# A change to a kernel

A Trainium2 kernel in raw Bass. Each change is traced through the code before it is run; then its result is given, and at the end why.

## The inputs

From the reference program:

~~~python
D_MODEL = 1024
BATCH = 1
SEQ = 256
DEPTH = 1
DEC_BATCH = 1
DEC_SEQ = 1024
PAST_LEN = 128
D_MIX = D_MODEL
POOL_WIDTH = D_MIX // 2
POOL_WINDOWS = (2, 4, 8, 16)
POOL_GROUP = POOL_WIDTH // len(POOL_WINDOWS)
MLSTM_WIDTH = D_MIX - POOL_WIDTH
MLSTM_HEADS = 4
MLSTM_HEAD_DIM = MLSTM_WIDTH // MLSTM_HEADS
CHUNK = 128
N_GATE_COLS = 4 * MLSTM_HEADS
OFF_POOL = 0
OFF_Q = OFF_POOL + POOL_WIDTH
OFF_K = OFF_Q + MLSTM_WIDTH
OFF_V = OFF_K + MLSTM_WIDTH
OFF_O = OFF_V + MLSTM_WIDTH
OFF_G = OFF_O + MLSTM_WIDTH
P_IN = OFF_G + N_GATE_COLS
N_GROUPS = 4
EXPERTS_PER_GROUP = 8
N_EXPERTS = N_GROUPS * EXPERTS_PER_GROUP
TOP_K_INNER = 2
D_EXPERT = D_MODEL // 2
MOE_BLOCK = 128
EPS = 1e-6
kernel_name = "hymba_pool_mlstm_hmoe_encoder"
_drawn_inputs = setup_inputs
def setup_inputs(seed: int = 0) -> dict:
    key = jax.random.key(seed)
    ks = jax.random.split(key, 20)
    f32 = jnp.float32
    nrm = lambda k, shape, s: jax.random.normal(k, shape, f32) * s
    H = MLSTM_HEADS
    i_bias = nrm(ks[6], (DEPTH, 2 * H), 0.1)
    f_bias = jnp.tile(jnp.linspace(3.0, 6.0, H, dtype=f32), 2)[None, :] + nrm(ks[7], (DEPTH, 2 * H), 0.1)
    return {
        "x_prompt": nrm(ks[0], (BATCH, SEQ, D_MODEL), 1.0),
        "x_sample": nrm(ks[1], (DEC_BATCH, DEC_SEQ, D_MODEL), 1.0),
        "norm1_g": 1.0 + nrm(ks[2], (DEPTH, D_MODEL), 0.05),
        "w_in": nrm(ks[3], (DEPTH, D_MODEL, P_IN), D_MODEL ** -0.5),
        "pool_w": nrm(ks[4], (DEPTH, len(POOL_WINDOWS), POOL_GROUP, POOL_GROUP), POOL_GROUP ** -0.5),
        "pool_scale": 1.0 + nrm(ks[5], (DEPTH, POOL_WIDTH), 0.1),
        "gate_b": jnp.concatenate([i_bias, f_bias], axis=-1),
        "head_norm_g": 1.0 + nrm(ks[8], (DEPTH, MLSTM_WIDTH), 0.05),
        "w_out": nrm(ks[9], (DEPTH, D_MIX, D_MODEL), D_MIX ** -0.5),
        "norm2_g": 1.0 + nrm(ks[10], (DEPTH, D_MODEL), 0.05),
        "router_group_w": nrm(ks[11], (DEPTH, D_MODEL, N_GROUPS), D_MODEL ** -0.5),
        "router_group_b": nrm(ks[12], (DEPTH, N_GROUPS), 0.01),
        "router_expert_w": nrm(ks[13], (DEPTH, D_MODEL, N_GROUPS, EXPERTS_PER_GROUP), D_MODEL ** -0.5),
        "router_expert_b": nrm(ks[14], (DEPTH, N_GROUPS, EXPERTS_PER_GROUP), 0.01),
        "expert_w_gate": nrm(ks[15], (DEPTH, N_EXPERTS, D_MODEL, D_EXPERT), D_MODEL ** -0.5),
        "expert_w_up": nrm(ks[16], (DEPTH, N_EXPERTS, D_MODEL, D_EXPERT), D_MODEL ** -0.5),
        "expert_w_down": nrm(ks[17], (DEPTH, N_EXPERTS, D_EXPERT, D_MODEL), D_EXPERT ** -0.5),
        "final_norm_g": 1.0 + nrm(ks[18], (D_MODEL,), 0.05),
    }
def setup_inputs(seed=0):
    import zlib
    import numpy as np
    out = dict(_drawn_inputs(seed))
    spreads = {}
    factors = {'router_group_b': 3.399, 'router_expert_b': 3.554}
    for name, (base, spread) in spreads.items():
        noise = np.random.default_rng([zlib.crc32(name.encode()), seed]).standard_normal(out[name].shape)
        drawn = base * np.exp(spread * noise) if base else spread * noise
        out[name] = __import__('jax').numpy.asarray(drawn.astype(out[name].dtype))
    for name, factor in factors.items():
        out[name] = (out[name] * factor).astype(out[name].dtype)
    return out
~~~

## The kernel

This version passes the check below. Parts that the changes do not touch are left out, as marked.

~~~python
from contextlib import ExitStack
import numpy as np
import concourse.bass as bass
from concourse import mybir
F32 = mybir.dt.float32
F32R = mybir.dt.float32r
BF16 = mybir.dt.bfloat16
I32 = mybir.dt.int32
ALU = mybir.AluOpType
ACT = mybir.ActivationFunctionType
AX = mybir.AxisListType
P = 128
KB = 1024
EPS = 1e-6
MASKED = -1e30
def build(nc, x_prompt, x_sample, norm1_g, w_in, pool_w, pool_scale, gate_b, head_norm_g, w_out,
# ... lines 17 to 20 left out
    T = S0 + S1
    NT = T // P
    C0 = S0 // P
    KD = D // P
    NG = pool_w.shape[1]
    WINDOWS = (2, 4, 8, 16)
    H = head_norm_g.shape[1] // P
# ... lines 28 to 30 left out
    E = GR * EPG
    F = expert_w_gate.shape[3]
    KF = F // P
    NL = GR + E
    CAP = T
    SEGS = [(0, 512), (512, 512), (1024, 256)]
    assert (NT, KD, NG, H, KF, E) == (10, 8, 4, 4, 4, 32) and D == 1024
    xn2_dram = nc.dram_tensor("xn2_scratch", (T, D), F32).ap()
    y_dram = nc.dram_tensor("expert_rows", (2 * T + P, D), F32).ap()
# ... lines 40 to 45 stand in the diff
    top = [base]
    def at(name, off, shape, dt):
        return nc.alloc_sbuf_tensor_at(name, shape, dt, offset=off)
    def const(name, shape, dt=F32):
        size = int(np.prod(shape[1:])) * (2 if dt == BF16 else 4)
        off = top[0]
# ... lines 52 to 59 stand in the diff
    edge = const("edge", [P, NG, 16])
    wpool = const("wpool", [P, NG, P])
# ... lines 62 to 72 left out
    cols = const("cols", [P, NT, 3, 8])
    decay = const("decay", [P, 8, NT])
# ... lines 75 to 83 stand in the diff
    mlast = const("mlast", [64, NT])
    rgs = const("rgs", [P, NT, GR])
# ... lines 86 to 90 left out
    X0 = R0
    xT_hi = at("xT_hi", X0, [P, KD, T], F32R)
    xT_lo = at("xT_lo", X0 + 40 * KB, [P, KD, T], F32R)
    W0 = X0 + 80 * KB
# ... lines 95 to 97 left out
    Q0 = W0 + 40 * KB
    qT = at("qT", Q0, [P, H, T], F32)
    kT = at("kT", Q0 + 20 * KB, [P, H, T], F32)
# ... lines 101 to 111 left out
    g_i, g_f, g_e, g_b, g_m = (at(n, A0 + 5 * KB * i, [64, T], F32)
                               for i, n in enumerate(("g_i", "g_f", "g_e", "g_b", "g_m")))
    V0 = Q0 + 40 * KB + 4 * NT * H * (P + 1)
    ev = at("ev", V0, [P, 4, 512], F32)
    END = V0 + 8 * KB
    assert END <= nc.sbuf_usable_end, (END, nc.sbuf_usable_end, R0)
# ... lines 118 to 130 stand in the diff
        c_off[0] += (int(np.prod(shape[1:])) * 4 + 31) // 32 * 32
        return at(name, off, shape, dt)
# ... lines 133 to 144 left out
        off = m_off[0]
# ... lines 146 to 165 left out
    f_y = at("f_y", X0 + 4 * KB, [P, NT, 2, D], F32)
    f_sq = at("f_sq", X0 + (4 + 8 * NT) * KB, [P, D], F32)
    psum = nc.alloc_psum_tensor("psum", [P, 8, 512], F32)
# ... lines 169 to 171 left out
    with ctx:
        ctx.enter_context(nc.allow_non_contiguous_dma(reason="one word to a partition"))
        def sem(name):
            return ctx.enter_context(nc.semaphore(name))
# ... lines 176 to 178 left out
        ev_out = [sem(f"ev_out{i}") for i in range(4)]
        small_done, first_load = sem("small_done"), sem("first_load")
        pool_step, consts_done, bias_zero, edges_done, gate_slot_zero = (
            sem(n) for n in ("pool_step", "consts_done", "bias_zero", "edges_done", "gate_slot_zero"))
        sq_done, root_done, xn_done, xt_ready, xhi_done, xlo_done = (
            sem(n) for n in ("sq_done", "root_done", "xn_done", "xt_ready", "xhi_done", "xlo_done"))
# ... lines 185 to 195 stand in the diff
        g2_in = sem("g2_in")
        xc_in = [sem(f"xc_in{i}") for i in range(2)]
        hsum_done, hss_done, hroot_done, hrecip_done, hn_done, hT_ready, mixf_done, mixhi_done, mixlo_done = (
            sem(n) for n in ("hsum_done", "hss_done", "hroot_done", "hrecip_done", "hn_done", "hT_ready", "mixf_done",
                             "mixhi_done", "mixlo_done"))
        out_ready, x1_done, x1root_done, xn2_done, xn2T_ready, xn2T_done, logits_ready, logits_taken = (
            sem(n) for n in ("out_ready", "x1_done", "x1root_done", "xn2_done", "xn2T_ready", "xn2T_done", "logits_ready",
# ... lines 203 to 211 stand in the diff
        ehi_done, elo_done, piece_used, rows_ready_m, gx_zero, ext_ready, exhi_done, exlo_done = (
            sem(n) for n in ("ehi_done", "elo_done", "piece_used", "rows_ready_m", "gx_zero",
                             "ext_ready", "exhi_done", "exlo_done"))
        sg_done, h_ready, ht_ready, hthi_done, htlo_done, y_left, y_right, row_picked, row_placed = (
# ... lines 216 to 222 stand in the diff
        block = ctx.enter_context(nc.Block())
        U, G, U_LAST, O, K, Q, VV = 0, NG - 1, NG, NG + 1, NG + 1 + H, NG + 1 + 2 * H, NG + 1 + 3 * H
        NSL = VV + H
# ... lines 226 to 232 stand in the diff
        proj += [("g", G, s) for s in range(NS)]
        proj += [("u", U + c, s) for s in range(1, NS) for c in range(NG - 1)]
        for first, count, kind in ((U_LAST, 1, "u"), (O, H, "o"), (K, H, "k"), (Q, H, "q")):
# ... lines 236 to 239 left out
        NPROJ = len(proj)
# ... lines 241 to 244 left out
        def act_results(n):
            return sum(kind in "ukq" for kind, _, _ in proj[:n])
# ... lines 247 to 258 left out
        ring = []
        for n, (kind, m, s) in enumerate(proj):
# ... lines 261 to 265 left out
        def chunk_of(step, back):
            if not back:
                return step
            return C0 - 1 - step if step < C0 else NT - 1 - (step - C0)
        NU = 4 * NT
# ... lines 271 to 280 stand in the diff
            if not isinstance(value, int) or value >= 1:
                eng.wait_ge(s, value)
# ... lines 283 to 298 left out
        def _(sp):
# ... lines 300 to 328 left out
            for d in range(2):
                for kind in range(2):
                    c = kind * 2 * H + d * H
                    sp.dma_start(gbias[32 * d:32 * d + H, kind:kind + 1],
# ... lines 333 to 349 stand in the diff
                sp.dma_start(mixf[:, i % 2, 0:NG, :], pooled_dram[:, t * P:(t + 1) * P]
                             .rearrange("(g p) n -> p g n", p=P)).then_inc(c_in[i % 2], 16)
# ... lines 352 to 394 left out
            last = 2 * n_half - 1
            for c in range(4):
                down_in(last_piece(last, c), last, c)
            for b in range(2):
                sp.wait_ge(y_out[b], 16 * n_half)
# ... lines 400 to 406 stand in the diff
            sp.wait_ge(f_out, 16 * NT)
        @block.gpsimd
        def _(pool):
# ... lines 410 to 418 left out
            pool.affine_select(out=ident[:, :], in_=ident[:, :], compare_op=ALU.not_equal, fill=1.0, base=0,
                               pattern=[[-1, P]], channel_multiplier=1).then_inc(consts_done, 1)
            for t in range(3, NT):
                x_in_tile(t)
                if t == 5:
                    pool.wait_ge(wlo_done, G - 1)
# ... lines 425 to 439 stand in the diff
                for j in range(w // 2):
                    pool.memset(edge[:, g, j:j + 1], w / (j + w // 2)).then_inc(edges_done, 1)
                for j in range(w // 2 - 1):
                    pool.memset(edge[:, g, 15 - j:16 - j], w / (j + 1 + w // 2)).then_inc(edges_done, 1)
            pool.iota(rowval[:, :, :], pattern=[[T, 2], [P, NT]], base=0, channel_multiplier=1).then_inc(consts_done, 1)
            pool.iota(sentinel[:, :], pattern=[[0, E * CAP // 80 // P], [1, P]], base=2 * T,
# ... lines 446 to 452 stand in the diff
            for i, (kind, c, s) in enumerate(ring):
                a, n = SEGS[s]
                dram = ogate_dram if kind == "o" else pooled_dram
# ... lines 456 to 461 stand in the diff
            def entries_out(i):
                pool.wait_ge(slots_done, i + 1)
# ... lines 464 to 515 left out
        def _(pe):
            def product3(out, a, b, start, stop):
                (a_hi, a_lo), (b_hi, b_lo) = a, b
# ... lines 519 to 526 stand in the diff
                pe.wait_ge(xn_done, t + 1)
# ... lines 528 to 553 left out
            for n, (kind, m, s) in enumerate(proj):
# ... lines 555 to 566 left out
                if kind == "o" and n + 1 < NPROJ and proj[n + 1][0] == "k":
                    pe.wait_ge(ev_full, place["a", NG - 1, 2] + 1)
                    pe.wait_ge(rows_ready, 1)
                    for c in range(NT):
                        for kind, row in enumerate((g_m, g_i, g_b)):
                            o = (c % 3) * 108 + kind * 36
                            last = pe.transpose(psum[:, 4 + c // 3, o:o + 36], row[0:36, c * P:(c + 1) * P],
                                                ident[0:36, 0:36])
                    last.then_inc(turned, 1)
                    for r in range(2 * H):
# ... lines 577 to 584 stand in the diff
                for k in range(KD):
                    tok = slice(t * P, (t + 1) * P)
# ... lines 587 to 636 stand in the diff
                if i >= 1:
                    pe.wait_ge(mixf_done, i)
                for k in range(H):
                    last = pe.transpose(psum[:, 4, k * P:(k + 1) * P], h_fb[:, 0, order[i], k * P:(k + 1) * P],
# ... lines 641 to 754 left out
        def _(act):
            steps = [0]
            def link(ins):
                steps[0] += 1
                ins.then_inc(act_step, 1)
                act.wait_ge(act_step, steps[0])
# ... lines 761 to 765 left out
            def x_part(t):
                act.wait_ge(xt_ready, t + 1)
                b = 4 + 2 * (t % 2)
                for half in range(2):
                    ins = act.activation(xT_hi[:, 4 * half:4 * half + 4, t * P:(t + 1) * P],
                                         psum[:, b + half, :].rearrange("p (k n) -> p k n", k=4), ACT.Copy)
                ins.then_inc(xhi_done, 1)
# ... lines 773 to 778 stand in the diff
                src = psum[:, n % 4, 0:length]
                if kind != "g":
                    act.wait_ge(proj_ready, n + 1)
# ... lines 782 to 788 left out
                elif kind == "o":
                    i = place["o", m - O, s]
                    ring_slot(i)
                    act.activation(ev[:, i % 4, 0:length], src, ACT.Sigmoid).then_inc(ev_full, 1)
# ... lines 793 to 802 stand in the diff
                for m2 in parts_after.get(n, ()):
# ... lines 804 to 834 left out
                    w_part(t - 3)
# ... lines 836 to 863 stand in the diff
                for h in range(H):
                    ins = act.activation(h_fb[:, 1, t, h * P:(h + 1) * P], h_fb[:, 0, t, h * P:(h + 1) * P],
# ... lines 866 to 868 left out
            for n in range(NU):
                step, pair, d, ck = unit(n)
# ... lines 871 to 892 stand in the diff
                    act.activation(wo_hi[:, i, :], w_st[:, i % 2, :, :].rearrange("p k n -> p (k n)"),
                                   ACT.Copy).then_inc(wohi_done, 1)
# ... lines 895 to 1019 left out
        def _(dve):
            steps = [0]
            def link(ins):
                steps[0] += 1
                ins.then_inc(dve_step, 1)
                dve.wait_ge(dve_step, steps[0])
# ... lines 1026 to 1079 left out
            def by_direction(fn):
                fn(slice(0, 32), slice(0, T), slice(0, T))
                ins = None
                for a, b in ((0, S0), (S0, T)):
                    rev = slice(b - 1, a - 1 if a else None, -1)
                    ins = fn(slice(32, 64), slice(a, b), rev)
                return ins
# ... lines 1087 to 1115 left out
            def gate_rows_stabilised():
# ... lines 1117 to 1125 left out
                m_end = ends(g_m)
                for a, b in ((0, C0), (C0, NT)):
# ... lines 1128 to 1140 stand in the diff
                link(dve.tensor_tensor(chunked(g_f), chunked(g_e), per_chunk(mlast), ALU.subtract))
                link(turn(g_m, g_e))
# ... lines 1143 to 1145 left out
                dve.tensor_tensor(mlast[:, :], mprev[:, :], mlast[:, :], ALU.subtract).then_inc(rows_ready, 1)
            for n, (kind, m, s) in enumerate(proj):
                if kind == "g":
# ... lines 1149 to 1158 stand in the diff
                    dve.wait_ge(gates_took, 3)
                    dve.scalar_tensor_tensor(out=g_e[:, :], in0=g_f[:, :], scalar=-1.0, in1=g_f[:, :],
                                             op0=ALU.mult, op1=ALU.min).then_inc(g_abs, 1)
                    gate_rows()
                if n + 1 == last_use[NG - 2]:
                    gate_rows_stabilised()
                if n + 1 == last_use[U_LAST]:
# ... lines 1166 to 1217 stand in the diff
                    dve.tensor_tensor(wo_lo[:, i, :], w_st[:, i % 2, :, :].rearrange("p k n -> p (k n)"),
                                      wo_hi[:, i, :].bitcast(F32), ALU.subtract).then_inc(wolo_done, 1)
# ... lines 1220 to 1399 left out
            for c in range(4):
                lo_part(last_piece(last_i, c))
                if c == 0:
# ... lines 1403 to 1409 stand in the diff
                                         in1=x1[:, t, :], op0=ALU.mult, op1=ALU.add).then_inc(f_sum, 1)
# ... lines 1411 to 1441 left out
~~~

## The check

Each version is built for the chip and then run in the instruction-level simulator with its race detector on. The run must end, and the outputs must be finite and agree with the reference within bounds. A version can fail by a data race, a semaphore race, a deadlock, NaN or inf, wrong values, a read of memory that it has not written, or a refusal by the build. The simulator fills memory that was never written with NaN and refuses most reads of bytes that still belong to an earlier tile.

## Change 1, to the kernel above

~~~diff
--- before.py
+++ after.py
@@ -40,6 +40,9 @@
     list_dram = nc.dram_tensor("row_lists", (CAP * E, 1), I32).ap()
     pooled_dram = nc.dram_tensor("pooledT", (PW, T), F32).ap()
     ogate_dram = nc.dram_tensor("ogateT", (MW, T), F32).ap()
+    negm_dram = nc.dram_tensor("neg_max_rows", (2 * H, T), F32).ap()
+    inter_dram = nc.dram_tensor("inter_rows", (2 * H, T), F32).ap()
+    units_dram = nc.dram_tensor("mlstm_units", (2 * NT, P, 2, 6 * P), F32).ap()
     def tokens(t, a, b):
         return (a[0, t * P:(t + 1) * P, :] if t < C0 else b[0, (t - C0) * P:(t - C0 + 1) * P, :])
     base = (nc.sbuf_base + 63) // 64 * 64
@@ -52,8 +55,6 @@
         top[0] += (size + 31) // 32 * 32
         return at(name, off, shape, dt)
     ident = const("ident", [P, P])
-    identb = const("identb", [P, P], BF16)
-    maskb = const("maskb", [P, 2, P], BF16)
     laterb = const("laterb", [P, P], BF16)
     onesb = const("onesb", [P, P], BF16)
     zero_row = const("zero_row", [64, P])
@@ -75,9 +76,9 @@
     stat = const("stat", [P, 4, NT])
     hstat = const("hstat", [P, 2, NT, H])
     slot_i = const("slot_i", [P, NT, 2], I32)
-    row_picks = const("row_picks", [P, 8], F32R)
-    e_inter = const("e_inter", [P, T], F32R)
-    negm = const("negm", [P, T], F32R)
+    inter_rows = const("inter_rows", [P, T])
+    negm_rows = const("negm_rows", [P, T])
+    top_rows = top[0] - 8 * T
     rt = at("rt", top[0] - 4 * T, [P, 512], F32)
     sentinel = at("sentinel", top[0] - 4 * T, [80, E * CAP // 80], I32)
     mprev = const("mprev", [64, NT])
@@ -118,13 +119,14 @@
     h_fb = at("h_fb", X0, [P, 2, NT, MW], F32)
     wo_hi = at("wo_hi", X0 + 40 * KB, [P, KD, D], F32R)
     state = at("state", X0 + 72 * KB, [P, 2, H, P + 1], F32)
-    dn = at("dn", X0 + 77 * KB, [P, 2, 2], F32)
-    rdn = at("rdn", X0 + 77 * KB + 64, [P, 2, 2], F32)
+    dn = at("dn", X0 + 77 * KB, [P, 4, 2], F32)
+    rdn = at("rdn", X0 + 77 * KB + 64, [P, 4, 2], F32)
     wo_lo = at("wo_lo", W0, [P, KD, D], F32R)
-    uk = at("uk", V0, [P, 2, 2, P], F32)
-    wgt = at("wgt", V0 + 2 * KB, [P, 2, 2, P], F32)
-    sT = at("sT", V0 + 4 * KB, [P, 2, 2, P], F32)
-    qi = at("qi", X0 + 77 * KB + 128, [P, 2, 2, P], F32)
+    blk = [at(f"blk{i}", off, [P, 2, 3, 2, P], F32) for i, off in enumerate((V0, top_rows, W0 + 32 * KB))]
+    first_units = at("first_units", X0 + 40 * KB, [P, KD, T], F32)
+    units = at("units", Q0, [P, 8, 6, P], F32)
+    def unit_part(n, kind, hh_):
+        return (first_units[:, 2 * kind + hh_, n * P:(n + 1) * P] if n < 4 else units[:, n % 8, 2 * kind + hh_, :])
     c_off = [Q0]
     def cbuf(name, shape, dt=F32):
         off = c_off[0]
@@ -185,11 +187,16 @@
         pads_zero, whi_done, wlo_done, proj_ready, act_took, gates_took, v_took = (
             sem(n) for n in ("pads_zero", "whi_done", "wlo_done", "proj_ready", "act_took", "gates_took", "v_took"))
         pooled, mixer_ready, ev_full = sem("pooled"), sem("mixer_ready"), sem("ev_full")
-        g_abs, g_exp, g_ln, rows_ready, turned, dec_ready, cols_done, v_ones, state_zero, e_inter_exp, e_inter_hi, e_inter_done = (
+        g_abs, g_exp, g_ln, rows_ready, turned, dec_ready, cols_done, v_ones, inter_done, rows_out = (
             sem(n) for n in ("g_abs", "g_exp", "g_ln", "rows_ready", "turned", "dec_ready", "cols_done", "v_ones",
-                             "state_zero", "e_inter_exp", "e_inter_hi", "e_inter_done"))
-        kq_ready, nm_ready, uk_done, wgt_done, s_done, qi_done, kv_ready, rdn_done, state_done, h_done = (
-            sem(n) for n in ("kq_ready", "nm_ready", "uk_done", "wgt_done", "s_done", "qi_done", "kv_ready", "rdn_done", "state_done", "h_done"))
+                             "inter_done", "rows_out"))
+        nm_in = [sem(f"nm_in{i}") for i in range(3)]
+        inter_in = [sem(f"inter_in{i}") for i in range(3)]
+        blk_out = [sem(f"blk_out{i}") for i in range(3)]
+        masked, kq_ready, wgt_done, s_done = (sem(n) for n in ("masked", "kq_ready", "wgt_done", "s_done"))
+        tile_in = [sem(f"tile_in{i}") for i in range(NT)]
+        unit_in = tile_in[0:8]
+        kv_ready, rdn_done, state_done, h_done = (sem(n) for n in ("kv_ready", "rdn_done", "state_done", "h_done"))
         wo_load = [sem(f"wo_load{i}") for i in range(2)]
         wohi_done, wolo_done = sem("wohi_done"), sem("wolo_done")
         c_in = [sem(f"c_in{i}") for i in range(2)]
@@ -203,9 +210,8 @@
                              "logits_taken"))
         xn2_out = [sem(f"xn2_out{i}") for i in range(2)]
         list_out = [sem(f"list_out{i}") for i in range(2)]
-        chosen_done, rank_ready, slots_done, count_ready, rounds_done, wexp_done, wts_done = (
-            sem(n) for n in ("chosen_done", "rank_ready", "slots_done", "count_ready", "rounds_done", "wexp_done",
-                             "wts_done"))
+        chosen_done, rank_ready, slots_done, count_ready, rounds_done, wexp_done = (
+            sem(n) for n in ("chosen_done", "rank_ready", "slots_done", "count_ready", "rounds_done", "wexp_done"))
         e_load = [sem(f"e_load{i}") for i in range(NST)]
         first_rows, later_rows = sem("first_rows"), sem("later_rows")
         gx_load = [sem(f"gx_load{i}") for i in range(2)]
@@ -216,7 +222,6 @@
             sem(n) for n in ("sg_done", "h_ready", "ht_ready", "hthi_done", "htlo_done", "y_left", "y_right",
                              "row_picked", "row_placed"))
         y_out = [sem(f"y_out{i}") for i in range(2)]
-        f_in = [sem(f"f_in{i}") for i in range(NT)]
         f_out, gf_in, f_sum, f_root, f_done = sem("f_out"), sem("gf_in"), sem("f_sum"), sem("f_root"), sem("f_done")
         pool_past = sem("pool_past")
         dve_step, act_step = sem("dve_step"), sem("act_step")
@@ -226,7 +231,7 @@
         COL = {U: 0, U_LAST: (NG - 1) * P, Q: PW, K: PW + MW, VV: PW + 2 * MW, O: PW + 3 * MW}
         GATES = PW + 4 * MW
         N_EDGE = sum(w - 1 for w in WINDOWS)
-        N_CONST = 10
+        N_CONST = 7
         proj, mixer_after = [], {}
         NS = len(SEGS)
         proj += [("u", U + c, 0) for c in range(NG - 1)]
@@ -271,10 +276,17 @@
         def unit(n):
             step, pair, d = n // 4, n // 2 % 2, n % 2
             return step, pair, d, chunk_of(step, d)
+        def states_kept(n):
+            return sum(carries(m // 4) for m in range(n))
         def complete_after(t):
             return 4 * (C0 if t < C0 else max(t, NT - 1 + C0 - t) + 1)
         order = sorted(range(NT), key=complete_after)
         EARLY = NT - 4
+        BLOCKS = [(c, pair) for c in sorted(range(NT), key=lambda c: min(s for s in range(NT) for b in range(2)
+                                                                          if chunk_of(s, b) == c)) for pair in range(2)]
+        NB = len(BLOCKS)
+        def from_zero(step):
+            return step in (0, C0)
         def carries(step):
             return step not in (C0 - 1, NT - 1)
         def wait(eng, s, value):
@@ -333,17 +345,71 @@
                                  gate_b[0:1, c:c + H].rearrange("a h -> h a")).then_inc(consts_in, 16)
             for m in range(2, NSL):
                 slice_in(m)
-            for i in range(KD):
-                if i < 2:
+                if m == K + 1:
+                    sp.wait_ge(rows_ready, 1)
+                    for d in range(2):
+                        sp.dma_start(negm_dram[d * H:(d + 1) * H, :],
+                                     negm_rows[32 * d:32 * d + H, :]).then_inc(rows_out, 16)
+                if m == Q + 2:
+                    sp.wait_ge(inter_done, 1)
+                    for d in range(2):
+                        sp.dma_start(inter_dram[d * H:(d + 1) * H, :],
+                                     inter_rows[32 * d:32 * d + H, :]).then_inc(rows_out, 16)
+            def block_in(i):
+                ck, pair = BLOCKS[i]
+                tok = slice(ck * P, (ck + 1) * P)
+                if i == 0:
+                    sp.wait_ge(rows_out, 64)
+                    for j in range(4):
+                        sp.wait_ge(ev_out[j], 16 * len(ring[j::4]))
+                elif i == 2:
                     sp.wait_ge(wlo_done, NSL)
-                else:
+                elif i >= 3:
+                    sp.wait_ge(blk_out[i % 3], 16 * (i // 3))
+                for kind, rows, arrived in ((0, negm_dram, nm_in), (2, inter_dram, inter_in)):
+                    for d in range(2):
+                        sp.dma_start(blk[i % 3][:, d, kind, :, :],
+                                     rows[d * H + 2 * pair:d * H + 2 * pair + 2, tok].unsqueeze(0)
+                                     .broadcast_to([P, 2, P])).then_inc(arrived[i % 3], 16)
+            def block_out(i):
+                sp.wait_ge(s_done, i + 1)
+                sp.dma_start(units_dram[i].rearrange("p d n -> p (d n)"),
+                             blk[i % 3][:, :, :, :, :].rearrange("p d k h n -> p (d k h n)")).then_inc(blk_out[i % 3], 16)
+            def unit_load(n):
+                step, pair, d, ck = unit(n)
+                if n >= 12:
+                    sp.wait_ge(kv_ready, n - 7)
+                dst = first_units[:, 0:6, n * P:(n + 1) * P] if n < 4 else units[:, n % 8, :, :]
+                sp.dma_start(dst, units_dram[BLOCKS.index((ck, pair)), :, d, :]
+                             .rearrange("p (k n) -> p k n", n=P)).then_inc(unit_in[n % 8], 16)
+            def wo_in(i):
+                if i >= 2:
                     sp.wait_ge(wolo_done, i - 1)
                 sp.dma_start(w_st[:, i % 2, :, :].rearrange("p k n -> p (k n)"),
                              w_out[0, i * P:(i + 1) * P, :]).then_inc(wo_load[i % 2], 16)
-            for i in range(4):
-                sp.wait_ge(ev_out[i], 16 * len(ring[i::4]))
+            for i in range(3):
+                block_in(i)
+            for i in range(NB):
+                block_out(i)
+                if i + 3 < NB:
+                    block_in(i + 3)
+                if i == NB // 2:
+                    sp.wait_ge(proj_ready, NPROJ + 4)
+                    for n in range(4):
+                        unit_load(n)
+            for j in range(3):
+                sp.wait_ge(blk_out[j], 16 * len(range(j, NB, 3)))
+            for n in range(4, 12):
+                unit_load(n)
+                if n == 4:
+                    wo_in(0)
+                    wo_in(1)
+            for n in range(12, NU):
+                unit_load(n)
+                if n % 4 == 0 and 2 <= n // 4 - 1 < KD:
+                    wo_in(n // 4 - 1)
             sp.wait_ge(h_done, NU)
-            sp.wait_ge(state_done, NU)
+            sp.wait_ge(state_done, states_kept(NU))
             for i, t in enumerate(order):
                 if i >= 2:
                     sp.wait_ge(mixlo_done, i - 1)
@@ -400,7 +466,7 @@
             sp.dma_start(gf_b[:, :], final_norm_g.rearrange("(a d) -> a d", a=1).broadcast_to([P, D])).then_inc(gf_in, 16)
             for t in range(NT):
                 for k in range(2):
-                    sp.dma_start(f_y[:, t, k, :], y_dram[k * T + t * P:k * T + (t + 1) * P, :]).then_inc(f_in[t], 16)
+                    sp.dma_start(f_y[:, t, k, :], y_dram[k * T + t * P:k * T + (t + 1) * P, :]).then_inc(tile_in[t], 16)
             for t in range(NT):
                 sp.wait_ge(f_done, t + 1)
                 sp.dma_start(tokens(t, y_prompt, y_sample), x1[:, t, :]).then_inc(f_out, 16)
@@ -425,15 +491,9 @@
                     pool.memset(w_st[:, G % 2, :, :], 0.0).then_inc(gate_slot_zero, 1)
             pool.memset(zero_row[:, :], 0.0).then_inc(consts_done, 1)
             pool.memset(onesb[:, :], 1.0).then_inc(consts_done, 1)
-            for tile, value in ((identb[:, :], 0.0), (maskb[:, :, :], 0.0), (laterb[:, :], 1.0),
-                                (edge[:, :, :], 1.0)):
+            for tile, value in ((laterb[:, :], 1.0), (edge[:, :, :], 1.0)):
                 pool.memset(tile, value).then_inc(pool_step, 1)
-            pool.wait_ge(pool_step, 5)
-            pool.affine_select(out=identb[:, :], in_=identb[:, :], compare_op=ALU.not_equal, fill=1.0, base=0,
-                               pattern=[[-1, P]], channel_multiplier=1).then_inc(consts_done, 1)
-            for d, sign in enumerate((1, -1)):
-                pool.affine_select(out=maskb[:, d, :], in_=maskb[:, d, :], compare_op=ALU.is_ge, fill=MASKED, base=0,
-                                   pattern=[[sign, P]], channel_multiplier=-sign).then_inc(consts_done, 1)
+            pool.wait_ge(pool_step, 3)
             pool.affine_select(out=laterb[:, :], in_=laterb[:, :], compare_op=ALU.is_ge, fill=0.0, base=-1,
                                pattern=[[1, P]], channel_multiplier=-1).then_inc(consts_done, 1)
             for g, w in enumerate(WINDOWS):
@@ -446,7 +506,7 @@
                       channel_multiplier=0).then_inc(pool_step, 1)
             pool.iota(ramp_i[:, 0:EPG], pattern=[[-1, EPG]], base=EPG, channel_multiplier=0).then_inc(pool_step, 1)
             pool.iota(ramp_i[:, EPG:EPG + E], pattern=[[1, E]], base=0, channel_multiplier=0).then_inc(pool_step, 1)
-            pool.wait_ge(pool_step, 8)
+            pool.wait_ge(pool_step, 6)
             pool.tensor_copy(ramp[:, :], ramp_i[:, 0:EPG]).then_inc(consts_done, 1)
             pool.tensor_copy(ebase[:, :], ramp_i[:, EPG:EPG + E]).then_inc(consts_done, 1)
             pool.dma_start(list_dram.rearrange("(q n) a -> q (n a)", q=80), sentinel[:, :]).then_inc(list_set, 16)
@@ -456,6 +516,13 @@
                 pool.wait_ge(ev_full, i + 1)
                 pool.dma_start(dram[c * P:(c + 1) * P, a:a + n], ev[:, i % 4, 0:n]).then_inc(ev_out[i % 4], 16)
             pool.wait_ge(list_set, 16)
+            for i in range(NB):
+                pool.wait_ge(nm_in[i % 3], 32 * (i // 3 + 1))
+                for d, sign in enumerate((1, -1)):
+                    logw = blk[i % 3][:, d, 0, :, :]
+                    ins = pool.affine_select(out=logw, in_=logw, compare_op=ALU.is_ge, fill=MASKED, base=0,
+                                             pattern=[[0, 2], [sign, P]], channel_multiplier=-sign)
+                ins.then_inc(masked, 1)
             for t in order:
                 pool.wait_ge(h_done, complete_after(t))
                 pool.tensor_tensor(h_fb[:, 0, t, :], h_fb[:, 0, t, :], h_fb[:, 1, t, :], ALU.add).then_inc(hsum_done, 1)
@@ -519,8 +586,6 @@
                 pe.matmul(out, a_hi, b_hi, start=start, stop=False)
                 pe.matmul(out, a_hi, b_lo, start=False, stop=False)
                 return pe.matmul(out, a_lo, b_hi, start=False, stop=stop)
-            def picks(r):
-                return row_picks[:, r:r + 1].broadcast_to([P, P])
             def one_row(row):
                 return ident[0:64, row:row + 1].broadcast_to([64, P])
             def x_transposes(t):
@@ -577,8 +642,24 @@
                         last = pe.matmul(psum[:, 7, 256 + r * NT:256 + (r + 1) * NT], one_row(32 * (r // H) + r % H), mlast[:, :],
                                          start=True, stop=True)
                     last.then_inc(dec_ready, 1)
+            def block_scores(i):
+                ck, pair = BLOCKS[i]
+                tok = slice(ck * P, (ck + 1) * P)
+                if i == 0:
+                    pe.wait_ge(cols_done, 1)
+                    pe.wait_ge(act_took, act_results(NPROJ))
+                if i >= 4:
+                    pe.wait_ge(s_done, i - 3)
+                for hh_ in range(2):
+                    pe.transpose(psum[:, 4 + i % 4, hh_ * P:(hh_ + 1) * P], kT[:, 2 * pair + hh_, tok], ident[:, :])
+                for hh_ in range(2):
+                    last = pe.matmul(psum[:, 4 + i % 4, (2 + hh_) * P:(3 + hh_) * P], kT[:, 2 * pair + hh_, tok],
+                                     qT[:, 2 * pair + hh_, tok], start=True, stop=True)
+                last.then_inc(kq_ready, 1)
             for t in range(NT):
                 n = NPROJ + t
+                for i in range(max(2 * t - 1, 0), 2 * t + 1 + (t == NT - 1)):
+                    block_scores(i)
                 if t == 0:
                     pe.wait_ge(wlo_done, NSL)
                 bank_free(pe, n)
@@ -587,50 +668,27 @@
                     last = product3(psum[:, n % 4, :], (xT_hi[:, k, tok], xT_lo[:, k, tok]),
                                     (w_hi[:, :, k, :], w_lo[:, :, k, :]), k == 0, k == KD - 1)
                 last.then_inc(proj_ready, 1)
-            def unit_scores(n):
-                step, pair, d, ck = unit(n)
-                tok = slice(ck * P, (ck + 1) * P)
-                heads = (2 * pair, 2 * pair + 1)
-                if n >= 2:
-                    pe.wait_ge(qi_done, n - 1)
-                for hh_, h in enumerate(heads):
-                    pe.transpose(psum[:, 4 * d, hh_ * P:(hh_ + 1) * P], kT[:, h, tok], ident[:, :])
-                for hh_, h in enumerate(heads):
-                    last = pe.matmul(psum[:, 4 * d, (2 + hh_) * P:(3 + hh_) * P], kT[:, h, tok], qT[:, h, tok],
-                                     start=True, stop=True)
-                last.then_inc(kq_ready, 1)
-                for hh_, h in enumerate(heads):
-                    out = psum[:, 4 * d + 1, hh_ * P:(hh_ + 1) * P]
-                    pe.matmul(out, identb[:, :], maskb[:, d, :], start=True, stop=False)
-                    pe.matmul(out, picks(d * H + h), negm[:, tok], start=False, stop=True)
-                for hh_, h in enumerate(heads):
-                    last = pe.matmul(psum[:, 4 * d + 1, (2 + hh_) * P:(3 + hh_) * P],
-                                     picks(d * H + h), e_inter[:, tok], start=True, stop=True)
-                last.then_inc(nm_ready, 1)
             def unit_rows(n):
                 step, pair, d, ck = unit(n)
-                heads = (2 * pair, 2 * pair + 1)
-                pe.wait_ge(qi_done, n + 1)
-                if n >= 2:
-                    pe.wait_ge(h_done, n - 1)
-                    pe.wait_ge(state_done, n - 1)
-                for hh_, h in enumerate(heads):
-                    out = psum[:, 4 * d + 2, hh_ * (P + 1):(hh_ + 1) * (P + 1)]
-                    pe.matmul(out, qi[:, d, hh_, :], state[:, d, h, :], start=True, stop=False)
-                    last = pe.matmul(out, sT[:, d, hh_, :], v[:, ck, h, :], start=False, stop=True)
+                pe.wait_ge(unit_in[n % 8], 16 * (n // 8 + 1))
+                if n >= 4:
+                    pe.wait_ge(h_done, n - 3)
+                    pe.wait_ge(state_done, states_kept(n - 3))
+                for hh_ in range(2):
+                    h = 2 * pair + hh_
+                    out = psum[:, n % 4, hh_ * (P + 1):(hh_ + 1) * (P + 1)]
+                    if not from_zero(step):
+                        pe.matmul(out, unit_part(n, 2, hh_), state[:, d, h, :], start=True, stop=False)
+                    last = pe.matmul(out, unit_part(n, 0, hh_), v[:, ck, h, :], start=from_zero(step), stop=True)
                 if carries(step):
-                    for hh_, h in enumerate(heads):
-                        last = pe.matmul(psum[:, 4 * d + 3, hh_ * (P + 1):(hh_ + 1) * (P + 1)], uk[:, d, hh_, :],
-                                         v[:, ck, h, :], start=True, stop=True)
+                    for hh_ in range(2):
+                        last = pe.matmul(psum[:, 4 + n % 4, hh_ * (P + 1):(hh_ + 1) * (P + 1)], unit_part(n, 1, hh_),
+                                         v[:, ck, 2 * pair + hh_, :], start=True, stop=True)
                 last.then_inc(kv_ready, 1)
             pe.wait_ge(v_took, NT)
             pe.wait_ge(v_ones, 1)
-            pe.wait_ge(state_zero, 1)
-            pe.wait_ge(cols_done, 1)
-            unit_scores(0)
+            pe.wait_ge(s_done, NB)
             for n in range(NU):
-                if n + 1 < NU:
-                    unit_scores(n + 1)
                 unit_rows(n)
             def h_transposes(i):
                 pe.wait_ge(hn_done, i + 1)
@@ -773,6 +831,17 @@
             def ring_slot(i):
                 if i >= 4:
                     act.wait_ge(ev_out[i % 4], 16 * (i // 4))
+            def gate_columns():
+                for b in range(4):
+                    cs = min(3, NT - 3 * b)
+                    for kind in range(3):
+                        for d in range(2):
+                            src = psum[:, 4 + b, 0:cs * 108].rearrange("p (c r) -> p c r", c=cs)
+                            o = kind * 36 + 32 * d
+                            act.activation(cols[:, 3 * b:3 * b + cs, kind, d * H:(d + 1) * H], src[:, :, o:o + H],
+                                           ACT.Exp if kind else ACT.Copy)
+                act.activation(decay[:, :, :], psum[:, 7, 256:256 + 2 * H * NT].rearrange("p (r c) -> p r c", r=2 * H),
+                               ACT.Exp).then_inc(cols_done, 1)
             def take(n):
                 kind, m, s = proj[n]
                 a, length = SEGS[s]
@@ -793,10 +862,8 @@
                 elif kind == "k":
                     if m == K and s == 0:
                         act.wait_ge(dec_ready, 1)
-                        act.activation(g_e[:, :], g_e[:, :], ACT.Exp).then_inc(e_inter_exp, 1)
-                        act.wait_ge(e_inter_exp, 1)
-                        act.activation(e_inter[0:64, :], g_e[:, :], ACT.Copy).then_inc(e_inter_hi, 1)
-                        act.wait_ge(e_inter_done, 1)
+                        act.activation(inter_rows[0:64, :], g_e[:, :], ACT.Exp).then_inc(inter_done, 1)
+                        gate_columns()
                     act.activation(kT[:, m - K, a:a + length], src, ACT.Copy, scale=float(P) ** -0.5).then_inc(act_took, 1)
                 elif kind == "q":
                     act.activation(qT[:, m - Q, a:a + length], src, ACT.Copy).then_inc(act_took, 1)
@@ -836,28 +903,27 @@
             x_part(NT - 1)
             for n in range(2, NPROJ):
                 take(n)
-            act.wait_ge(turned, 1)
-            act.wait_ge(dec_ready, 1)
-            for b in range(4):
-                cs = min(3, NT - 3 * b)
-                for kind in range(3):
-                    for d in range(2):
-                        src = psum[:, 4 + b, 0:cs * 108].rearrange("p (c r) -> p c r", c=cs)
-                        o = kind * 36 + 32 * d
-                        act.activation(cols[:, 3 * b:3 * b + cs, kind, d * H:(d + 1) * H], src[:, :, o:o + H],
-                                       ACT.Exp if kind else ACT.Copy)
-            act.activation(decay[:, :, :], psum[:, 7, 256:256 + 2 * H * NT].rearrange("p (r c) -> p r c", r=2 * H),
-                           ACT.Exp).then_inc(cols_done, 1)
-            for t in range(NT):
+            def v_part(t):
                 act.wait_ge(proj_ready, NPROJ + t + 1)
                 src = psum[:, (NPROJ + t) % 4, :].rearrange("p (h n) -> p h n", h=H)
                 if t == 0:
                     act.wait_ge(v_ones, 1)
                 act.activation(v[:, t, 0:H - 1, 0:P], src[:, 1:H, :], ACT.Copy)
                 act.activation(v[:, t, H - 1, 0:P], src[:, 0, :], ACT.Copy).then_inc(v_took, 1)
-            for i in range(4):
-                act.wait_ge(ev_out[i], 16 * len(ring[i::4]))
-            act.wait_ge(cols_done, 1)
+            def block_weights(i):
+                ck, pair = BLOCKS[i]
+                act.wait_ge(masked, i + 1)
+                for d in range(2):
+                    for hh_ in range(2):
+                        r = d * H + 2 * pair + hh_
+                        wgt = blk[i % 3][:, d, 0, hh_, :]
+                        ins = act.activation(wgt, wgt, ACT.Exp, bias=cols[:, ck, 0, r:r + 1])
+                ins.then_inc(wgt_done, 1)
+            block_weights(0)
+            for t in range(NT):
+                for i in range(2 * t + 1, min(2 * t + 3, NB)):
+                    block_weights(i)
+                v_part(t)
             def head_squares(i):
                 t = order[i]
                 act.wait_ge(hsum_done, i + 1)
@@ -871,22 +937,13 @@
                 while squared < NT and complete_after(order[squared]) + 5 <= n:
                     head_squares(squared)
                     squared += 1
-                act.wait_ge(kq_ready, n + 1)
-                if n >= 2:
-                    act.wait_ge(kv_ready, n - 1)
+                act.wait_ge(rdn_done, n + 1)
                 for hh_ in range(2):
-                    r = d * H + 2 * pair + hh_
-                    ins = act.activation(uk[:, d, hh_, :], psum[:, 4 * d, hh_ * P:(hh_ + 1) * P], ACT.Copy,
-                                         scale=cols[:, ck, 2, r:r + 1])
-                ins.then_inc(uk_done, 1)
-                act.wait_ge(nm_ready, n + 1)
-                if n >= 2:
-                    act.wait_ge(s_done, n - 1)
-                for hh_ in range(2):
-                    r = d * H + 2 * pair + hh_
-                    ins = act.activation(wgt[:, d, hh_, :], psum[:, 4 * d + 1, hh_ * P:(hh_ + 1) * P], ACT.Exp,
-                                         bias=cols[:, ck, 0, r:r + 1])
-                ins.then_inc(wgt_done, 1)
+                    h = 2 * pair + hh_
+                    ins = act.activation(h_fb[:, d, ck, h * P:(h + 1) * P],
+                                         psum[:, n % 4, hh_ * (P + 1):hh_ * (P + 1) + P], ACT.Copy,
+                                         scale=rdn[:, n % 4, hh_:hh_ + 1])
+                ins.then_inc(h_done, 1)
                 if n % 4 == 3 and step < KD:
                     i = step
                     act.wait_ge(wo_load[i % 2], 16 * (i // 2 + 1))
@@ -1128,13 +1185,7 @@
                     dve.tensor_tensor(mprev[:, a + 1:b], m_end[:, a:b - 1], b_end[:, a:b - 1], ALU.add)
                 link(dve.tensor_copy(mlast[:, :], m_end))
                 dve.wait_ge(list_set, 16)
-                link(by_direction(lambda r, o, i: dve.tensor_scalar(negm[r, o], g_m[r, i], -1.0, None, ALU.mult)))
-                by_direction(lambda r, o, i: dve.scalar_tensor_tensor(
-                    out=negm[64 + r.start:64 + r.stop, o], in0=g_m[r, i], scalar=-1.0, in1=negm[r, o].bitcast(F32),
-                    op0=ALU.mult, op1=ALU.subtract))
-                for d in range(2):
-                    dve.tensor_tensor(row_picks[:, d * H:(d + 1) * H], ident[:, 32 * d:32 * d + H],
-                                      ident[:, 64 + 32 * d:64 + 32 * d + H], ALU.add)
+                by_direction(lambda r, o, i: dve.tensor_scalar(negm_rows[r, o], g_m[r, i], -1.0, None, ALU.mult))
                 dve.tensor_tensor(chunked(g_i), per_chunk(mprev), chunked(g_m), ALU.subtract)
                 link(dve.scalar_tensor_tensor(out=g_b[:, :], in0=g_f[:, :], scalar=-1.0, in1=g_m[:, :],
                                               op0=ALU.mult, op1=ALU.subtract))
@@ -1149,10 +1200,6 @@
                     if s == 0:
                         dve.wait_ge(xlo_done, NT)
                     gates_in(s, n)
-                if kind == "k" and m == K and s == 0:
-                    dve.wait_ge(e_inter_hi, 1)
-                    dve.tensor_tensor(e_inter[64:P, :], g_e[:, :], e_inter[0:64, :].bitcast(F32),
-                                      ALU.subtract).then_inc(e_inter_done, 1)
                 for m2 in parts_after.get(n, ()):
                     w_part(m2)
                 if kind == "g" and s == NS - 1:
@@ -1166,52 +1213,56 @@
                     dve.wait_ge(edges_done, N_EDGE)
                     for g in range(NG):
                         pool_group(g)
-            dve.wait_ge(e_inter_done, 1)
+            dve.wait_ge(cols_done, 1)
             dve.memset(v[:, :, :, P:P + 1], 1.0).then_inc(v_ones, 1)
+            def block_products(i):
+                ck, pair = BLOCKS[i]
+                tok = slice(ck * P, (ck + 1) * P)
+                keys = psum[:, 4 + i % 4, 0:2 * P].rearrange("p (h n) -> p h n", h=2)
+                scores = psum[:, 4 + i % 4, 2 * P:4 * P].rearrange("p (h n) -> p h n", h=2)
+                dve.wait_ge(inter_in[i % 3], 32 * (i // 3 + 1))
+                dve.wait_ge(kq_ready, i + 1)
+                qi = blk[i % 3][:, :, 2, :, :]
+                for d in range(2):
+                    dve.tensor_tensor(qi[:, d, :, :], qi[:, d, :, :], qT[:, 2 * pair:2 * pair + 2, tok], ALU.mult)
+                for d in range(2):
+                    r = d * H + 2 * pair
+                    dve.tensor_tensor(blk[i % 3][:, d, 1, :, :], keys,
+                                      cols[:, ck, 2, r:r + 2].unsqueeze(2).broadcast_to([P, 2, P]), ALU.mult)
+                dve.wait_ge(wgt_done, i + 1)
+                for d in range(2):
+                    ins = dve.tensor_tensor(blk[i % 3][:, d, 0, :, :], scores, blk[i % 3][:, d, 0, :, :], ALU.mult)
+                ins.then_inc(s_done, 1)
+            for i in range(NB):
+                block_products(i)
             dve.wait_ge(proj_ready, NPROJ + NT)
-            dve.memset(state[:, :, :, :], 0.0).then_inc(state_zero, 1)
-            def pair_of(x):
-                return x[:, 0:2 * (P + 1)].rearrange("p (h n) -> p h n", h=2)
-            def weighted(n):
-                step, pair, d, ck = unit(n)
-                tok = slice(ck * P, (ck + 1) * P)
-                dve.wait_ge(wgt_done, n + 1)
-                if n >= 2:
-                    dve.wait_ge(kv_ready, n - 1)
-                dve.tensor_tensor(sT[:, d, :, :], psum[:, 4 * d, 2 * P:4 * P].rearrange("p (h n) -> p h n", h=2),
-                                  wgt[:, d, :, :], ALU.mult).then_inc(s_done, 1)
-                dve.tensor_tensor(qi[:, d, :, :], qT[:, 2 * pair:2 * pair + 2, tok],
-                                  psum[:, 4 * d + 1, 2 * P:4 * P].rearrange("p (h n) -> p h n", h=2),
-                                  ALU.mult).then_inc(qi_done, 1)
             def heads_out(n):
                 step, pair, d, ck = unit(n)
                 r = d * H + 2 * pair
                 dve.wait_ge(kv_ready, n + 1)
-                num = pair_of(psum[:, 4 * d + 2, :])
-                wait(dve, h_done, n - 1)
-                link(dve.tensor_tensor(dn[:, d, :], num[:, :, P], cols[:, ck, 1, r:r + 2], ALU.max))
-                link(dve.scalar_tensor_tensor(out=dn[:, d, :], in0=num[:, :, P], scalar=-1.0,
-                                              in1=dn[:, d, :], op0=ALU.mult, op1=ALU.max))
-                dve.reciprocal(rdn[:, d, :], dn[:, d, :]).then_inc(rdn_done, 1)
-                if carries(step):
-                    for hh_ in range(2):
-                        ins = dve.scalar_tensor_tensor(
-                            out=state[:, d, 2 * pair + hh_, :], in0=state[:, d, 2 * pair + hh_, :],
-                            scalar=decay[:, r + hh_, step:step + 1],
-                            in1=psum[:, 4 * d + 3, hh_ * (P + 1):(hh_ + 1) * (P + 1)], op0=ALU.mult, op1=ALU.add)
-                else:
-                    ins = dve.memset(state[:, d, 2 * pair:2 * pair + 2, :], 0.0)
-                ins.then_inc(state_done, 1)
-                dve.wait_ge(rdn_done, n + 1)
-                dve.tensor_tensor(h_fb[:, d, ck, 2 * pair * P:(2 * pair + 2) * P].rearrange("p (h n) -> p h n", h=2),
-                                  num[:, :, 0:P], rdn[:, d, :].unsqueeze(2).broadcast_to([P, 2, P]),
-                                  ALU.mult).then_inc(h_done, 1)
-            dve.wait_ge(cols_done, 1)
+                num = psum[:, n % 4, 0:2 * (P + 1)].rearrange("p (h n) -> p h n", h=2)
+                gained = psum[:, 4 + n % 4, 0:2 * (P + 1)].rearrange("p (h n) -> p h n", h=2)
+                def keep(hh_):
+                    old = state[:, d, 2 * pair + hh_, :]
+                    return dve.scalar_tensor_tensor(out=old, in0=old, scalar=decay[:, r + hh_, step:step + 1],
+                                                    in1=gained[:, hh_, :], op0=ALU.mult, op1=ALU.add)
+                wait(dve, h_done, n - 3)
+                steps[0] += 2
+                dve.tensor_tensor(dn[:, n % 4, :], num[:, :, P], cols[:, ck, 1, r:r + 2], ALU.max).then_inc(dve_step, 1)
+                if carries(step) and from_zero(step):
+                    dve.tensor_copy(state[:, d, 2 * pair:2 * pair + 2, :], gained).then_inc(state_done, 1)
+                elif carries(step):
+                    keep(0)
+                dve.wait_ge(dve_step, steps[0] - 1)
+                dve.scalar_tensor_tensor(out=dn[:, n % 4, :], in0=num[:, :, P], scalar=-1.0, in1=dn[:, n % 4, :],
+                                         op0=ALU.mult, op1=ALU.max).then_inc(dve_step, 1)
+                if carries(step) and not from_zero(step):
+                    keep(1).then_inc(state_done, 1)
+                dve.wait_ge(dve_step, steps[0])
+                dve.reciprocal(rdn[:, n % 4, :], dn[:, n % 4, :]).then_inc(rdn_done, 1)
             for n in range(NU + 1):
                 if n < NU:
-                    weighted(n)
-                if n >= 1:
-                    heads_out(n - 1)
+                    heads_out(n)
                 if n % 4 == 0 and 1 <= n // 4 <= KD:
                     i = n // 4 - 1
                     dve.wait_ge(wohi_done, i + 1)
@@ -1403,7 +1454,7 @@
                     y_half(last_i - 1, 0, down_piece(last_i, 3)[0] + 1)
             y_half(last_i, 1, last_piece(last_i, 3)[0] + 1)
             def final_sum(t):
-                dve.wait_ge(f_in[t], 32)
+                dve.wait_ge(tile_in[t], 32 + 16 * len(range(t, NU, 8)) * (t < 8))
                 link(dve.scalar_tensor_tensor(out=x1[:, t, :], in0=f_y[:, t, 0, :], scalar=wts[:, 0, t:t + 1],
                                               in1=x1[:, t, :], op0=ALU.mult, op1=ALU.add))
                 dve.scalar_tensor_tensor(out=x1[:, t, :], in0=f_y[:, t, 1, :], scalar=wts[:, 1, t:t + 1],
~~~

### Trace

1. Hunks in order.
- DRAM scratch `negm_dram`, `inter_dram` (8 x 1280) and `units_dram` (20,128,2,768) added.
- `identb`, `maskb` removed; `row_picks`, `e_inter`, `negm` become `inter_rows`, `negm_rows`; `top_rows = top[0] - 8*T`.
- `dn`, `rdn` get 4 slots; `blk` has three buffers (V0, top_rows, W0+32K); `first_units` at X0+40K, `units` at Q0.
- Semaphores: new `nm_in`, `inter_in`, `blk_out`, `masked`, `tile_in`, with `unit_in = tile_in[0:8]`; `N_CONST` 10 to 7.
- SP: row stores, block loads and stores, unit loads, `wo_in`; the pool masks; PE gets `block_scores`, `unit_rows`; ACT gets `gate_columns`, `block_weights` and the head scaling; DVE gets `block_products` and a new `heads_out`; `final_sum` waits on `tile_in`.

2. Constants. Removed increments of `consts_done`: one for identb and two for maskb, so 10 - 3 = 7. `pool_step`: one earlier memset (old wait 5 = 1 + 4), now 1 + 2 = 3; the later wait was 8, now 6. These agree.

3. Sizes. `blk` is 2*3*2*128*4 = 6144 bytes. V0 has 8 KiB (`ev`). `top_rows` starts at `inter_rows`: two tiles of 5120 bytes, 10240 in all, so `blk[1]` covers `inter_rows` and 1024 bytes of `negm_rows`. W0+32K+6K = 38K, under the 40K before Q0. `units` is 8*6*128*4 = 24 KiB from Q0: all 20 KiB of qT and 4 KiB of kT. `first_units` is [P,8,1280] fp32, 40 KiB over `xT_lo`; it is used at kinds 0..5 and columns 0..511. `rt` and `sentinel` sit at top[0] - 4T, which is `negm_rows`. `qi` was at X0+77K+128; `rdn` at +64 with 4*2*4 = 32 bytes fits.

4. Do `blk[1]` loads overwrite `inter_rows` before it is stored? `block_in(0)` waits `rows_out` 64: two stores at K+1 and two at Q+2, 4*16 = 64. SP order then covers `block_in(1)`. `sentinel` was read by the `list_dram` DMA; DVE waits `list_set` 16 before writing `negm_rows`, and `rows_ready` follows.

5. Is `inter_rows` exponentiated from a finished `g_e`? ACT waits `dec_ready`, which PE sends after `turned`, after `rows_ready`; the stabilised rows are ordered on DVE before `rows_ready`. Are the `negm_rows` writes finished at `rows_ready`? `rows_ready` is on a later DVE instruction; the writes precede several `link` waits on the same FIFO, so completion is in order by then.

6. Can the in-stream SP waits deadlock? At m = K+1 SP waits `rows_ready`. Numbering: U=0, G=3, U_LAST=4, O=5, K=9, Q=13, VV=17. SP has issued slices through K+1=10 when it waits. `rows_ready` comes in `gate_rows_stabilised`, run at n+1 = `last_use[NG-2]`, in the first part of `proj`, needing slices below U_LAST plus w parts after them. Those need slices up to a few beyond, and slices through 10 are issued. At m = Q+2 = 15 SP waits `inter_done`, given when ACT takes the first k projection, which needs slice K=9 and `dec_ready`. `dec_ready` needs PE at the end of the o projections and ring evictions by the pool. No cycle shows: all weights up to 15 are already requested.

7. `gate_columns` moved inside `take` for K, s=0. It reads banks 4 to 7, written by PE's transposes before `turned` and the decay matmuls before `dec_ready`; `dec_ready` is the later increment on PE, which completes in order. PE's next writes to banks 4..7 are `block_scores`, which at i=0 waits `cols_done`. DVE reading `cols` waits `cols_done`. Does ACT read `cols` as bias without a wait? `block_weights` waits `masked`, which follows `nm_in`, which follows `rows_out` 64, hence `inter_done` only; `inter_done` precedes `gate_columns`. However `block_in(0)` also waits `ev_out`, and PE/SP work lies between. On ACT, many `take` instructions run between, in FIFO. SP's `nm_in` also requires reaching m=NSL-1; slices 19 and 20 need `w_part` progress, and ACT runs those parts later in its queue. The gap is wide.

8. Block buffers. `block_in(0)` writes V0 = `ev`: it waits all `ev_out`, complete. `blk[2]` lies at W0+32K, the tail of the weight area; it waits `wlo_done` NSL. `w_hi`, `w_lo`, `w_st` addresses stand in omitted lines, so which of them owns W0+32K cannot be read. W0 spans 40 KiB; if w_st is there, all its readers have finished at `wlo_done` NSL provided ACT's `whi_done` precedes. The new `wo_in` writes `w_st` after that. `wo_lo` at W0 is 8*1024*4 = 32 KiB, ending exactly where `blk[2]` starts; `w_st` holds two slots of 4 KiB at 32..40K if it lies there, which would overlap `blk[2]`. `wo_in(0)` comes after all `blk_out` waits, so it is ordered either way.

9. Kinds per block: 0 = negm to weight to sT, 1 = keys, 2 = inter to qi. `nm_in[i%3]` gets two DMAs of 16, 32 per block: waits 32*(i//3+1). The next increments on that semaphore come after `blk_out`, hence after `s_done`, after `masked`; DVE waits on `inter_in` precede `s_done`. Ordered. Chain: pool masks both d, ACT waits `masked`, DVE waits `wgt_done`, then `s_done` on the last instruction, FIFO. Pool affine_select on each d touches the same cores' partitions. Mask: d=0 keeps (query - key) >= 0 with pattern over n and partition as key: sign +1, channel -1. The old mask was the same.

10. `block_out` rearranges dest [P, 2*768] and source "p (d k h n)", 1536 columns; order d,k,h,n matches (2, 6*128). Block i index equals `BLOCKS` index. `unit_load` reads [:, d, :] as (k n) with k = 2*kind+hh. Matches `unit_part`.

11. PE schedule: t=0 runs block 0; t=1 runs 1,2; t=9 runs 17,18,19. Total 20. Block i waits `s_done` i-3. ACT: weights 0; t=0: 1,2 then v_part(0); t=9: 19. Does ACT stall PE? v_part(t) follows weights 2t+1, 2t+2. weights(2) needs `masked` 3, i.e. `blk[2]` in, i.e. `wlo_done` NSL: already from ACT/DVE part work in the `proj` loop. weights(3) needs `block_in(3)`, after blk_out[0] of block 0, after s_done 1, which needs kq_ready 1 and wgt 1. PE v projection t uses bank n%4, freed after v_part(t-4). At t=4 PE (bank of v_part(0)) has issued blocks through 8 first; block 8 needs s_done 5, needing wgt_done 5 (block 4), which sits in t=1 on ACT, before v_part(1) and needing only v_part(0) done, proj t=0. No cycle. ACT v_part(0) waits `v_ones`, issued by DVE after `cols_done`. Fine.

12. SP at i=10: waits `proj_ready` NPROJ+4, PE at t=3, whose preceding blocks reach 6 only; block 10 stored, so available. But `first_units` overwrites `xT_lo` columns: 6 kinds x columns 0..511, tokens of tiles t=0..3. PE v projections read xT_lo for tile t; tiles 0..3 finished at NPROJ+4. Good: the columns match. Are units 0..3's blocks already stored at i=10? Units 0..3: step 0, chunks 0 and C0-1 = 1 (C0=2). BLOCKS order by first step: chunk 0 and 1 first, so indices 0..3. `block_out(10)` has been issued, and `block_in(13)` waited blk_out[1] 64, covering blocks 1,4,7,10. Block 0 was covered by block_in(3), and blocks 2, 3 by block_in(5), block_in(6). Ordered.

13. `units` loads for n=4..11 overwrite qT and kT. SP has waited all `blk_out`, implying all `s_done`, so qT reads by DVE and PE, and kT reads by PE via `kq_ready`, are complete. n=4..11 take slots 4..7,0..3. n=12 waits `kv_ready` 5, unit 4 done; slot 4. Good. `unit_in[n%8]`: n=8 shares semaphore 0 with n=0, issued without waiting unit 0's consumption. PE waits 16 for n=0, 32 for n=8. Could n=8's DMA fill the first 16? `unit_load(0)` is issued with no wait before `unit_load(8)`, so unit 8's partial increments could mix with unit 0's while PE waits for 16.

14. Is that wait really open? PE reaches `unit_rows(0)` after `s_done` NB and `v_took` NT. Unit 8's load is issued after SP waits all `blk_out`, including block 19. Nothing on SP waits `unit_in`. So DMA n=0 (16 pieces) and n=8 are both in flight possibly, and the wait `unit_in[0] >= 16` can be met by a mixture. The same holds for n=1,2,3 with 9,10,11. Pairs 4/12 are different: n=12 waits `kv_ready` 5, after PE waited for unit 4. The Trainium skill's page on DMA engines warns of precisely two in-flight DMAs sharing one semaphore. In time, units 0..3 are issued near i=10 while 8..11 come after block 19, with many store waits between, so data would be landed in practice; a detector that works by happens-before would still flag it.

15. Does any wait order unit 0's completion before unit 8's increment? PE's wait at n=0 could precede, but SP has no PE-derived wait after that point until n=12. `blk_out` semaphores belong to other DMAs, and the DMA page says completion is not FIFO per issuing engine. So the increments of n=8 are unordered with the wait for 16.

16. Other places. `state_done`: one per carrying unit; `states_kept(n-3)` counts units below n-3. Steps 1 and 9 do not carry; from_zero steps 0 and 2 do. With n>=4, state written by unit n-4 (same pair, d) is counted. `h_done` n-3 frees bank n%4. Bank 4+n%4 (gained) was read by DVE before `state_done`; for a non-carrying unit none written. `keep(0)` completion before `keep(1)` follows FIFO. `wait(h_done, n-3)` protects rdn slots. DVE reads num and ACT reads the bank after `rdn_done`: no collision. `tile_in[t]` in the end: semaphores 0..7 got 16*5 = 80 from units; 32+80 = 112. Those f_y loads come after all units were consumed via `h_done` NU. ACT's `head_squares` still waits.

17. Weighing: order of space, values and waits otherwise holds. The one fault is the shared `unit_in` semaphore for n and n+8 with n in 0..3, which a wait for 16 can meet by different increments. It exists on every schedule and the detector would meet it when unit 8's increment is issued. The forecast is a semaphore race.

Verdict before the run: it fails with a semaphore race (chance of passing: 22 in 100).

### Result

The version passed the check. It also gave the right result on a Trainium2 chip.

## Why change 1 passed

A near version failed with a data race:

~~~text
PsumBankConflict: PSUM bank conflict (core 0): DVE READ(psum) and the earlier Activation READ(psum) both use PSUM bank 4, partitions 0-31, and nothing orders them: the earlier instruction is Activation instruction #156 and engine DVE is only synchronized with Activation instructions through #154.
Prior Instruction I-5508 : ACT Activation out=[dt.float32@blk0_109_set+384:[[1536, 128], [1, 128]]] in=[dt.float32@psum_set+2176:[[4096, 128], [1, 128]], 0, dt.float32@cols_66_set+17:[[240, 128], [1, 1]], 0] func=ActivationFunctionType.Copy  update:S[ukf_done]++1
[cut]
~~~

From that version to this one (the hunks that bear on the fault; 8 others are left out):

~~~diff
--- before.py
+++ after.py
@@ -915,19 +913,4 @@
             def block_weights(i):
                 ck, pair = BLOCKS[i]
-                act.wait_ge(kq_ready, i + 1)
-                if i >= 3:
-                    act.wait_ge(blk_out[i % 3], 16 * (i // 3))
-                if i == 1:
-                    act.wait_ge(rows_out, 64)
-                elif i == 2:
-                    act.wait_ge(wlo_done, NSL)
-                elif i == 0:
-                    for j in range(4):
-                        act.wait_ge(ev_out[j], 16 * len(ring[j::4]))
-                for hh_ in range(2):
-                    r = 2 * pair + hh_
-                    ins = act.activation(blk[i % 3][:, 0, 1, hh_, :], psum[:, 4 + i % 4, hh_ * P:(hh_ + 1) * P], ACT.Copy,
-                                         scale=cols[:, ck, 2, r:r + 1])
-                ins.then_inc(ukf_done, 1)
                 act.wait_ge(masked, i + 1)
                 for d in range(2):
@@ -1243,7 +1226,8 @@
                 for d in range(2):
                     dve.tensor_tensor(qi[:, d, :, :], qi[:, d, :, :], qT[:, 2 * pair:2 * pair + 2, tok], ALU.mult)
-                dve.tensor_tensor(blk[i % 3][:, 1, 1, :, :], keys,
-                                  cols[:, ck, 2, H + 2 * pair:H + 2 * pair + 2].unsqueeze(2).broadcast_to([P, 2, P]),
-                                  ALU.mult)
+                for d in range(2):
+                    r = d * H + 2 * pair
+                    dve.tensor_tensor(blk[i % 3][:, d, 1, :, :], keys,
+                                      cols[:, ck, 2, r:r + 2].unsqueeze(2).broadcast_to([P, 2, P]), ALU.mult)
                 dve.wait_ge(wgt_done, i + 1)
                 for d in range(2):
~~~

The place most easily broken is PSUM bank `4 + i % 4` in the block phase. In the near version two engines read its `keys` half: ACT in `block_weights` (`ACT.Copy` into `blk[i % 3][:, 0, 1, hh_, :]`) and DVE in `block_products` for d=1. DVE's wait on `wgt_done` came after its `keys` read. The message shows ACT reading `psum_set+2176` (4*512+128: bank 4, hh_=1) and writing `blk0` at +384. The DVE instruction is cut off; likely it is that d=1 `tensor_tensor`, since the `scores` reads stand behind `wgt_done`.

This version deletes the ACT copies and lets DVE form both directions with `for d in range(2)`. `block_weights` then touches only `blk` and `cols`, and `v_part` reads banks 0 to 3. PE reuse is guarded by `pe.wait_ge(s_done, i - 3)`, the first reads by `dve.wait_ge(kq_ready, i + 1)`. The rule comes from the message and the Trainium skill's PSUM page: even two reads of one bank and quadrant by two engines collide.

For `unit_in`, the stores of blocks 11 to 19 follow unit loads 0 to 3 on SP. Both span 128 partitions, so k=16, and SP awaits every `blk_out` before issuing units 8 to 11.

The trace in hindsight. Steps 13 to 15 and 17 went wrong. Step 15 stated that "`blk_out` semaphores belong to other DMAs" and took the DMA page's not-FIFO sentence as final. That sentence's example is a later k=1 DMA against an earlier k=16 one. The same passage says the semaphore write lands only after every earlier write from that SDMA engine, across its queues. Units 0 to 3 are loaded at `i == NB // 2`; the stores of blocks 11 to 19 come later, and `sp.wait_ge(blk_out[j], 16 * len(range(j, NB, 3)))` precedes `unit_load(8)`. All have 128 partitions outermost, so all 16 engines are covered and the two increments on one semaphore do not overlap. How the race detector models this is not printed; it accepted the version.

No step asked which engines read bank `4 + i % 4` during the block phase, where the near version failed; step 16 looked only at the later unit phase. Step 7 closed on a "wide" gap, not on a wait: `block_weights(0)` has no `cols_done` wait, but its `masked` wait reaches back, through `nm_in` and SP's `wlo_done` waits, to ACT's `whi_done` increments after `gate_columns`.

To carry over. When two DMAs share a semaphore, check whether a wait on a later DMA from the same issuer with the same 16 engines lies between them before calling a race. When work on one PSUM bank is split between ACT and DVE, check each pair of reads for an order too.
